# A change to a kernel

A Trainium2 kernel in raw Bass. Each change is traced through the code before it is run; then its result is given, and at the end why.

## The inputs

From the reference program:

~~~python
D_MODEL = 1024
BATCH = 1
SEQ = 256
DEPTH = 2
CHUNK = 64
N_META = 16
N_PAD = CHUNK - N_META
N_MIXERS = 2
RMS_EPS = 1e-6
L2_EPS = 1e-6
GDN_QK_HEADS = 8
GDN_V_HEADS = 16
GDN_HEAD_DIM = 128
GDN_CONV = 4
GDN_KEY_DIM = GDN_QK_HEADS * GDN_HEAD_DIM
GDN_VAL_DIM = GDN_V_HEADS * GDN_HEAD_DIM
GDN_QKV_DIM = 2 * GDN_KEY_DIM + GDN_VAL_DIM
GDN_IN = GDN_QKV_DIM + GDN_VAL_DIM + 2 * GDN_V_HEADS
ML_HEADS = 4
ML_QK_DIM = 128
ML_V_DIM = 256
ML_GATE_CAP = 15.0
ML_QK_TOT = ML_HEADS * ML_QK_DIM
ML_V_TOT = ML_HEADS * ML_V_DIM
ML_IN = 2 * ML_QK_TOT + 2 * ML_V_TOT + 2 * ML_HEADS
FFN_DIM = 2816
FFN_CONV = 3
N_GDN_LAYERS = (DEPTH + 1) // 2
N_ML_LAYERS = DEPTH // 2
CONV_WIDTH = 512
CONV_K = 3
SWA_HEADS = 8
SWA_KV_HEADS = 2
SWA_HEAD_DIM = 64
WINDOW = 128
SWA_BLOCK = 128
GLA_HEADS = 4
GLA_DK = 64
GLA_DV = 128
GLA_GATE_RANK = 16
GLA_GATE_TAU = 16.0
GLA_CHUNK = 64
MLA_HEADS = 4
MLA_Q_RANK = 256
MLA_KV_RANK = 128
MLA_NOPE = 64
MLA_ROPE = 32
MLA_V = 128
MLA_BLOCK = 128
def setup_inputs(seed=0):
    out = dict(first_inputs(seed))
    for name, value in second_inputs(seed + 1).items():
        if name != "x":
            out[name + "_2"] = value
    return out
def setup_inputs(seed=0):
    import zlib
    import numpy as np
    out = dict(_drawn_inputs(seed))
    spreads = {}
    factors = {'ev_sinks_2': 8.0,
     'od_gla_w_gate_2': 3.784,
     'od_gla_b_gate_2': 8.0,
     'od_gla_norm_g_2': 8.0,
     'od_mla_q_norm_g_2': 8.0,
     'od_mla_kv_norm_g_2': 8.0}
    for name, (base, spread) in spreads.items():
        noise = np.random.default_rng([zlib.crc32(name.encode()), seed]).standard_normal(out[name].shape)
        drawn = base * np.exp(spread * noise) if base else spread * noise
        out[name] = __import__('jax').numpy.asarray(drawn.astype(out[name].dtype))
    for name, factor in factors.items():
        out[name] = (out[name] * factor).astype(out[name].dtype)
    return out
~~~

## The kernel

This version passes the check below. Parts that the changes do not touch are left out, as marked.

~~~python
import math
from contextlib import ExitStack
import numpy as np
import concourse.bass as bass
# ... lines 5 to 10 stand in the diff
D = 1024
KC = D // P
N_META, SEQ = 16, 256
T1 = N_META + SEQ
T2 = SEQ
RMS_EPS = L2_EPS = 1e-6
LN_EPS = 1e-5
GK, GV, GD = 8, 16, 128
# ... lines 19 to 22 left out
GATE_CAP = 15.0
FF = 2816
# ... lines 25 to 31 stand in the diff
        self.sem, self.seen, self.key = sem, 0, key
        self.table = table.setdefault(key, {})
        self.loop = None
    def mark(self, name):
        self.seen += 1
        if self.loop:
            self.table[name] = (self.loop[0], self.seen, None, self.loop[1])
        else:
            self.table[name] = (0, self.seen, 0, 1)
        return self.sem, 1
    def repeat(self, times):
        return _Repeat(self, times)
    def at(self, name, i=None):
        if name not in self.table:
            return self.sem, 1
        base, seen, per, times = self.table[name]
        per = self.table[("per", base)] if per is None and ("per", base) in self.table else (per or 0)
        if i is None:
            return self.sem, base + (times - 1) * per + seen
        return self.sem, i * per + (base + seen)
    def before(self, i):
        base = self.table.get("loop_base", 0)
# ... lines 54 to 59 left out
        self.base = s.seen
        s.table["loop_base"] = self.base
        s.loop, s.seen = (self.base, self.times), 0
# ... lines 63 to 66 left out
        s.seen, s.loop = self.base + self.times * s.seen, None
# ... lines 68 to 76 left out
AT, _n = {}, 0
for _name, _cols in PARAMS:
    AT[_name] = (_n, _n + _cols)
# ... lines 80 to 90 left out
PHASES = [("gdn_in", "tiles", 48), ("gdn_out", "wide", 16), ("up0", "tiles", 44), ("down0", "wide", 22),
          ("ml_in", "tiles", 24), ("ml_out", "wide", 8), ("up1", "tiles", 44), ("down1", "wide", 22),
          ("ev_in", "tiles", 18), ("ev_out", "wide", 8), ("up2", "tiles", 44), ("down2", "wide", 22),
          ("od_in", "tiles", 17), ("od_out", "wide", 8), ("up3", "tiles", 44), ("down3", "wide", 22)]
FIRST_BLOCK, _n = {}, 0
for _name, _kind, _count in PHASES:
    FIRST_BLOCK[_name] = _n
    _n += _count
NBLOCKS = _n
COUNT = {n: c for n, _, c in PHASES}
# ... lines 101 to 128 left out
def lay_out(a):
    f = FF
    stream, cols = [], {}
# ... lines 132 to 137 left out
    ev, od = a["ev_w_in_2"][0], a["od_w_in_2"][0]
# ... lines 139 to 154 left out
    stream = np.concatenate(stream, 0)
# ... lines 156 to 190 left out
    mla = np.concatenate([uq.reshape(2, P, 384).transpose(1, 0, 2).reshape(P, -1),
                          swapped.reshape(2, P, 384).transpose(1, 0, 2).reshape(P, -1),
                          ukv[:, :, :64].reshape(P, 256), ukv[:, :, 64:].reshape(P, 512)], 1)
    hs = np.concatenate([a["meta_tokens"], a["x"][0]], 0).T.reshape(KC, P, T1).transpose(1, 0, 2)
    return {name: np.ascontiguousarray(v) for name, v in dict(
        stream=stream, params=params, consts=constants(), mla=mla, hs=hs.reshape(P, -1)).items()}
SHAPES = dict(stream=(NBLOCKS, P, BLOCK), params=(P, NPARAM), consts=(P, NCONST), mla=(P, 2304),
              hs=(P, KC * T1))
def build(nc, stream, params, consts, mla, hs_in, out, table):
    ctx = ExitStack()
    def sb(name, shape):
# ... lines 202 to 219 stand in the diff
        return par[0:rows, lo:lo + n]
    def cn(name, rows=P, lo=0, cols=None):
        a, b = CAT[name]
        return con[0:rows, a + lo:a + lo + cols if cols else b]
    ones, ident = cn("ones"), cn("ident")
    loaded = sem("loaded")
# ... lines 226 to 231 stand in the diff
    stored = sem("stored")
    steps = {}
    def S(phase, engine):
        key = f"{phase}_{engine}"
        if key not in steps:
            steps[key] = Steps(sem(key), table, key)
        return steps[key]
    def sp_stream(sp):
        sp.dma_start(hs[:, :, :], hs_in.rearrange("p (c t) -> p c t", t=T1)).then_inc(hs_loaded, 16)
# ... lines 241 to 264 stand in the diff
                tile(j, i)
        for j in range(n // 8 * 8, n):
# ... lines 267 to 284 stand in the diff
            with pe.Fori(0, 2) as i:
                for k in range(1, 9):
                    rows(k, i)
            for k in range(17, 22):
                rows(k)
        else:
            for k in range(n):
                rows(k)
    NORM = {}
    def pe_sum(pe, name, g, src, engine, T, n=KC, sums="norm"):
# ... lines 295 to 299 left out
    def act_scale(act, name, g, dst, T, count, eps, ready):
        act.wait_ge(*S("norm", "pe").at(name))
        nc.scalar.activation(dst, bank[g % 8][:, 0:T], ACT.Ln, bias=eps, scale=1.0 / count).then_inc(bank_free, 1)
        act.wait_ge(bank_free, 8 + g + 1)
        nc.scalar.activation(dst, dst, ACT.Exp, scale=-0.5).then_inc(*S("norm", "act").mark(f"{name}_scale"))
    def pre_pe(pe, name, g):
        pe_sum(pe, name, g, lambda m: sq[:, m, :], "act", T1)
    def pre_act(act, name, g, ready):
# ... lines 308 to 326 stand in the diff
                dve.wait_ge(block_used, last_block)
            nc.vector.tensor_copy(y[:, m, :], bank[(g - 8 + m) % 8][:, 0:T1]).then_inc(bank_free, 1)
        dve.wait_ge(*S("norm", "act").at(f"{name}_scale"))
        for m in range(KC):
            nc.vector.scalar_tensor_tensor(y[:, m, :], y[:, m, :], pv("norm_w", row * KC + m), rs[:, 1, :],
                                           ALU.mult, ALU.mult).then_inc(*S("norm", "dve").mark(f"{name}_y{m}"))
        for m in range(KC):
# ... lines 334 to 412 stand in the diff
            pe.wait_ge(conv_taken, c if i is None else i * 16 + c)
        return ready
    G, _g = {}, 0
    for name, n in (("pre0", 1), ("gdn_g", 2), ("gdn_in", 48), ("gdn_out", 8), ("post0", 1), ("pre1", 1), ("up0", 44), ("down0", 8),
# ... lines 417 to 419 left out
                    ("od_g", 1), ("od_in", 17), ("od_out", 8), ("lm2", 1), ("lv2", 1), ("up3", 44), ("down3", 8), ("lm3", 1), ("lv3", 1)):
        G[name] = _g
        _g += n
    def used_after(phase):
# ... lines 424 to 430 stand in the diff
    wk = lambda lo, n: work[:, lo:lo + n]
    ktok = wk(0, 512).rearrange("p (c d) -> p c d", c=NCH)
# ... lines 433 to 438 left out
    row = lambda n: wk(2624 + n * T1, T1)[0:GV]
# ... lines 440 to 445 left out
        for n, (lo, m) in enumerate(cols):
# ... lines 447 to 450 left out
    def gdn_gates_act(act):
        g = G["gdn_g"]
        act.wait_ge(*S("gates", "pe").at("gdn0"))
# ... lines 454 to 481 stand in the diff
        mm = nc.tensor.matmul
        pe.wait_ge(bank_free, 8 + G["gdn_out"])
# ... lines 484 to 585 left out
        m, v, a_, pl = S("gdn", "pe"), S("gdn", "dve"), S("gdn", "act"), S("gdn", "pool")
# ... lines 587 to 590 left out
        A(t_row, t_row, ACT.Exp, scale=-1.0).then_inc(*a_.mark("e"))
        A(ea[:, 0:1], pv("gdn_a_log", rows=GV), ACT.Exp).then_inc(*a_.mark("ea"))
        act.wait_ge(*a_.at("e"))
        A(t_row, t_row, ACT.Ln, bias=1.0).then_inc(*a_.mark("softplus"))
# ... lines 595 to 644 left out
    def gdn_dve(dve):
        m, v, a_, pl = S("gdn", "pe"), S("gdn", "dve"), S("gdn", "act"), S("gdn", "pool")
        tt, ts, stt = nc.vector.tensor_tensor, nc.vector.tensor_scalar, nc.vector.scalar_tensor_tensor
# ... lines 648 to 661 left out
        tt(flat(el_tok), bank[4][0:CH, 0:64], flat(G_tok), ALU.subtract).then_inc(*v.mark("el_tok"))
# ... lines 663 to 669 stand in the diff
                ts(H[a][0][0:16], G_row, EYE[0:16, 2 * i + a, :], None, ALU.mult).then_inc(*v.mark(f"selG{a}"))
                ts(H[a][1][0:16], b_row, EYE[0:16, 2 * i + a, :], None, ALU.mult).then_inc(*v.mark(f"sel{a}"))
# ... lines 672 to 719 left out
            for a in range(2):
                h = 2 * i + a
# ... lines 722 to 728 stand in the diff
            for a in range(2):
                pool.wait_ge(*a_.at(f"EG{a}", i))
                nc.gpsimd.tensor_tensor(H[a][6], qn, H[a][2], ALU.mult).then_inc(*pl.mark(f"qd{a}"))
# ... lines 732 to 755 left out
        A(i_row, i_row, ACT.Tanh, scale=1.0 / GATE_CAP).then_inc(*s.mark("i"))
        A(f_row, f_row, ACT.Tanh, scale=1.0 / GATE_CAP).then_inc(*s.mark("tf"))
# ... lines 758 to 760 left out
        A(s_row, s_row, ACT.Exp, scale=-GATE_CAP).then_inc(*s.mark("ef"))
        act.wait_ge(*s.at("ef"))
        A(s_row, s_row, ACT.Ln, bias=1.0).then_inc(*s.mark("lf"))
# ... lines 764 to 774 left out
    def ml_gates_dve(dve):
        s, a_ = S("ml", "dve"), S("ml", "act")
        ts, stt, tt = nc.vector.tensor_scalar, nc.vector.scalar_tensor_tensor, nc.vector.tensor_tensor
# ... lines 778 to 791 left out
    def ml_in_act(act):
        g0, b0 = G["ml_in"], FIRST_BLOCK["ml_in"]
        for turn in range(2):
            with act.Fori(0, (2, 1)[turn]) as i:
                for j in range(8):
# ... lines 797 to 802 stand in the diff
        pe.wait_ge(bank_free, 8 + G["ml_out"])
        pe.wait_ge(*v.at("m"))
        for b, (lo, n) in enumerate(JB):
# ... lines 806 to 841 left out
        m, v, a_, pl = S("ml", "pe"), S("ml", "dve"), S("ml", "act"), S("ml", "pool")
# ... lines 843 to 872 left out
        m, v, a_, pl = S("ml", "pe"), S("ml", "dve"), S("ml", "act"), S("ml", "pool")
        ts, stt, tt = nc.vector.tensor_scalar, nc.vector.scalar_tensor_tensor, nc.vector.tensor_tensor
# ... lines 875 to 911 left out
    X = lambda k: hs[:, k, N_META:T1]
# ... lines 913 to 921 left out
    def ln_act(act, n, which, layer):
# ... lines 923 to 926 left out
        act.wait_ge(bank_free, 8 + g + 1)
        act_scale(act, name + "v", g + 1, rs[:, 0, 0:T2], T2, D, eps_ln, None)
        for m in range(KC):
# ... lines 930 to 935 stand in the diff
        stt = nc.vector.scalar_tensor_tensor
        dve.wait_ge(block_used, last_block)
# ... lines 938 to 940 left out
        for m in range(KC):
            stt(yt(m), bank[g % 8][:, 0:T2], -1.0 / D, yt(m), ALU.mult, ALU.add).then_inc(*st.mark(f"{name}_c{m}"))
        dve.wait_ge(*st.at(f"{name}_c7"))
        nc.vector.memset(rs[:, 1, 0:1], 0.0).then_inc(bank_free, 1)
# ... lines 945 to 964 stand in the diff
        U = len(units)
        for n in range(QB):
            W = 128 * (n + 1)
# ... lines 968 to 991 left out
        m, v, a_ = S(ph, "pe"), S(ph, "dve"), S(ph, "act")
# ... lines 993 to 1006 left out
        m, v, a_ = S(ph, "pe"), S(ph, "dve"), S(ph, "act")
        ts, stt, tt = nc.vector.tensor_scalar, nc.vector.scalar_tensor_tensor, nc.vector.tensor_tensor
# ... lines 1009 to 1042 left out
        m, a_ = S("swa", "pe"), S("swa", "act")
# ... lines 1044 to 1060 left out
    def even_dve(dve):
        v, pl = S("swa", "dve"), S("swa", "pool")
        attn_dve(dve, "swa", 8, 64 ** -0.5, cn("swa_mask"), True)
        for tap in range(3):
            for t in range(4):
# ... lines 1066 to 1070 left out
                else:
                    dve.wait_ge(*v.at(f"z{t}_{tap - 1}"))
# ... lines 1073 to 1083 stand in the diff
    def odd_pe(pe):
        m, v, a_, pl = S("gla", "pe"), S("gla", "dve"), S("gla", "act"), S("gla", "pool")
# ... lines 1086 to 1121 left out
        m, v, a_, pl = S("gla", "pe"), S("gla", "dve"), S("gla", "act"), S("gla", "pool")
# ... lines 1123 to 1131 left out
        A(LB, LB, ACT.Exp, scale=-1.0).then_inc(*a_.mark("e"))
        act.wait_ge(*a_.at("e"))
        A(LB, LB, ACT.Ln, bias=1.0).then_inc(*a_.mark("ln"))
# ... lines 1135 to 1154 left out
        m, v, a_, pl = S("gla", "pe"), S("gla", "dve"), S("gla", "act"), S("gla", "pool")
        ts, stt, tt = nc.vector.tensor_scalar, nc.vector.scalar_tensor_tensor, nc.vector.tensor_tensor
# ... lines 1157 to 1190 left out
        m, v, a_, pl = S("gla", "pe"), S("gla", "dve"), S("gla", "act"), S("gla", "pool")
# ... lines 1192 to 1199 left out
    MLAW = big[:, 24:33, :].rearrange("p a b -> p (a b)")[:, 0:2304]
    def mla_pe(pe):
        m, v, a_ = S("mla", "pe"), S("mla", "dve"), S("mla", "act")
# ... lines 1203 to 1206 left out
        last = mm(bank[4][:, 0:T2], ones, csq[2], start=True, stop=True)
# ... lines 1208 to 1232 left out
        m, v, a_ = S("mla", "pe"), S("mla", "dve"), S("mla", "act")
# ... lines 1234 to 1250 left out
    def mla_dve(dve):
        m, v, a_ = S("mla", "pe"), S("mla", "dve"), S("mla", "act")
        ts, stt, tt = nc.vector.tensor_scalar, nc.vector.scalar_tensor_tensor, nc.vector.tensor_tensor
# ... lines 1254 to 1263 left out
        for h in range(4):
            bk = bank[(0, 5, 6, 7)[h]]
# ... lines 1266 to 1273 left out
    def sp_out(sp):
        o = out.rearrange("p (c t) -> p c t", t=T2)
        for m in range(KC):
            sp.wait_ge(*S("norm", "act").at(f"ln3_x{m}"))
            sp.dma_start(o[:, m, :], X(m)).then_inc(stored, 16)
        sp.wait_ge(stored, 16 * KC)
    eps_1 = con_eps[:, 0:1]
# ... lines 1281 to 1287 stand in the diff
        sp_out(sp)
    @block.gpsimd
    def _(pool):
# ... lines 1291 to 1300 left out
        ffn_pool(pool, 3, G["up3"])
    @block.scalar
    def _(act):
# ... lines 1304 to 1414 stand in the diff
def kernel(**inputs):
# ... lines 1416 to 1418 left out
    for _ in range(2):
# ... lines 1420 to 1426 left out
~~~

## The check

Each version is built for the chip and then run in the instruction-level simulator with its race detector on. The run must end, and the outputs must be finite and agree with the reference within bounds. A version can fail by a data race, a semaphore race, a deadlock, NaN or inf, wrong values, a read of memory that it has not written, or a refusal by the build. The simulator fills memory that was never written with NaN and refuses most reads of bytes that still belong to an earlier tile.

## Change 1, to the kernel above

~~~diff
--- before.py
+++ after.py
@@ -5,6 +5,7 @@
 from concourse import mybir
 from concourse.alu_op_type import AluOpType as ALU
 F32 = mybir.dt.float32
+F32R = mybir.dt.float32r
 ACT = mybir.ActivationFunctionType
 AX = mybir.AxisListType.X
 P = 128
@@ -25,7 +26,9 @@
 FC = FF // P
 ALPHA = 4.0 ** 0.25
 NEG = -1.0e30
-SLOTS = 8
+WORK = 6720
+SLOTS = 4
+AHEAD = 3
 BLOCK = 8 * P
 class Steps:
     def __init__(self, sem, table, key):
@@ -202,18 +205,24 @@
         return ctx.enter_context(nc.sbuf_tensor(name, shape, F32))
     def sem(name):
         return ctx.enter_context(nc.semaphore(name))
-    ring = sb("ring", [P, SLOTS, BLOCK])
+    def shared(name, shape, other, other_shape):
+        with nc.sbuf_tensor(name, shape, F32) as first:
+            pass
+        return first, ctx.enter_context(nc.sbuf_tensor(other, other_shape, F32R))
+    raw = sb("raw", [P, SLOTS, BLOCK])
+    whi = ctx.enter_context(nc.sbuf_tensor("whi", [P, SLOTS, BLOCK], F32R))
+    wlo = ctx.enter_context(nc.sbuf_tensor("wlo", [P, SLOTS, BLOCK], F32R))
     par = sb("par", [P, NPARAM])
     con = sb("con", [P, NCONST])
     hs = sb("hs_sb", [P, KC, T1])
-    xn = sb("xn", [P, KC, T1])
+    xf, xs = shared("xf", [P, 2 * KC, T1], "xs", [P, 2 * KC, T1])
     y = sb("y", [P, KC, T1])
     sq = sb("sq", [P, KC, T1])
     rs = sb("rs", [P, 2, T1])
-    big = sb("big", [P, 48, T1])
-    mix = sb("mix", [P, 16, T1])
+    big, hf = shared("big", [P, 48, T1], "hf", [P, 2 * FC, T1])
+    mix = sb("mix", [P, KC, T1])
     cv = sb("cv", [P, 8, T1])
-    work = sb("work", [P, 10600])
+    work = sb("work", [P, WORK])
     bank = [ctx.enter_context(nc.psum_tensor(f"bank{i}", [P, 512], F32)) for i in range(8)]
     def pv(name, k=0, n=1, rows=P):
         lo = AT[name][0] + k
@@ -226,6 +235,8 @@
     hs_loaded = sem("hs_loaded")
     mla_loaded = sem("mla_loaded")
     block_loaded = [sem(f"block_loaded{s}") for s in range(SLOTS)]
+    hi_split = sem("hi_split")
+    block_split = sem("block_split")
     block_used = sem("block_used")
     bank_free = sem("bank_free")
     conv_taken = sem("conv_taken")
@@ -241,24 +252,48 @@
         sp.dma_start(con[:, :], consts).then_inc(loaded, 16)
         sp.dma_start(par[:, :], params).then_inc(loaded, 16)
         for s in range(SLOTS):
-            sp.dma_start(ring[:, s, :], stream[s]).then_inc(block_loaded[s], 16)
+            sp.dma_start(raw[:, s, :], stream[s]).then_inc(block_loaded[s], 16)
         rounds = NBLOCKS // SLOTS
         with sp.Fori(0, rounds - 1) as r:
             for s in range(SLOTS):
-                sp.wait_ge(block_used, r * SLOTS + (s + 1))
-                sp.dma_start(ring[:, s, :], stream[(r + 1) * SLOTS + s]).then_inc(block_loaded[s], 16)
+                sp.wait_ge(block_split, r * SLOTS + (s + 1))
+                sp.dma_start(raw[:, s, :], stream[(r + 1) * SLOTS + s]).then_inc(block_loaded[s], 16)
         for n in range(rounds * SLOTS, NBLOCKS):
-            sp.wait_ge(block_used, n - SLOTS + 1)
-            sp.dma_start(ring[:, n % SLOTS, :], stream[n]).then_inc(block_loaded[n % SLOTS], 16)
-    def pe_tiles(pe, phase, g0, rhs):
+            sp.wait_ge(block_split, n - SLOTS + 1)
+            sp.dma_start(raw[:, n % SLOTS, :], stream[n]).then_inc(block_loaded[n % SLOTS], 16)
+    def split_hi(act, n, i=0):
+        s = n % SLOTS
+        act.wait_ge(block_loaded[s], i * (16 * 8 // SLOTS) + 16 * (n // SLOTS + 1))
+        if n >= SLOTS:
+            act.wait_ge(block_used, i * 8 + (n - SLOTS + 1))
+        nc.scalar.activation(whi[:, s, :], raw[:, s, :], ACT.Copy).then_inc(hi_split, 1)
+    def split_lo(dve, n, i=0):
+        s = n % SLOTS
+        dve.wait_ge(hi_split, i * 8 + (n + 1))
+        nc.vector.tensor_tensor(wlo[:, s, :], raw[:, s, :], whi[:, s, :].bitcast(F32), ALU.subtract).then_inc(block_split, 1)
+    def split_all(engine, split, phase, lo=0):
+        b0 = FIRST_BLOCK[phase] + AHEAD + lo
+        n = min(COUNT[phase] - lo, NBLOCKS - b0)
+        if n >= 16:
+            with engine.Fori(0, n // 8) as i:
+                for j in range(8):
+                    split(engine, b0 + j, i)
+        for j in range(n // 8 * 8 if n >= 16 else 0, n):
+            split(engine, b0 + j)
+    def three(out_, slot, c, hi, lo, start, stop):
+        w = slice(c * P, (c + 1) * P)
+        nc.tensor.matmul(out_, whi[:, slot, w], hi, start=start, stop=False)
+        nc.tensor.matmul(out_, whi[:, slot, w], lo, start=False, stop=False)
+        return nc.tensor.matmul(out_, wlo[:, slot, w], hi, start=False, stop=stop)
+    def pe_tiles(pe, phase, g0):
         b0, n = FIRST_BLOCK[phase], COUNT[phase]
-        def tile(j, i=0, turn=0):
-            slot, g = (b0 + j) % SLOTS, g0 + j
-            pe.wait_ge(block_loaded[slot], i * 16 + 16 * ((b0 + j) // SLOTS + 1))
+        T = T1 if b0 < FIRST_BLOCK["ev_in"] else T2
+        def tile(j, i=0):
+            g = g0 + j
+            pe.wait_ge(block_split, i * 8 + (b0 + j + 1))
             pe.wait_ge(bank_free, i * 8 + (g + 1))
             for k in range(KC):
-                last = nc.tensor.matmul(rhs_out(g, phase), ring[:, slot, k * P:(k + 1) * P], rhs(k),
-                                        start=(k == 0), stop=(k == KC - 1))
+                last = three(rhs_out(g, phase), (b0 + j) % SLOTS, k, xs[:, k, 0:T], xs[:, KC + k, 0:T], k == 0, k == KC - 1)
             last.then_inc(block_used, 1)
         with pe.Fori(0, n // 8) as i:
             for j in range(8):
@@ -267,18 +302,17 @@
             tile(j)
     def rhs_out(g, phase):
         return bank[g % 8][:, 0:T1 if FIRST_BLOCK[phase] < FIRST_BLOCK["ev_in"] else T2]
-    def pe_wide(pe, phase, g0, rhs, ready):
+    def pe_wide(pe, phase, g0, ready):
         b0, n = FIRST_BLOCK[phase], COUNT[phase]
+        T = T1 if b0 < FIRST_BLOCK["ev_in"] else T2
         pe.wait_ge(bank_free, g0 + 8)
         def rows(k, i=None):
             at = k if i is None else i * 8 + k
-            turn = 0 if i is None else i
-            slot = (b0 + k) % SLOTS
-            pe.wait_ge(block_loaded[slot], turn * 16 + 16 * ((b0 + k) // SLOTS + 1))
+            lo = n + k if i is None else i * 8 + (n + k)
+            pe.wait_ge(block_split, (0 if i is None else i * 8) + (b0 + k + 1))
             ready(pe, k, i)
             for m in range(8):
-                last = nc.tensor.matmul(rhs_out(g0 + m, phase), ring[:, slot, m * P:(m + 1) * P], rhs(at),
-                                        start=(k == 0), stop=(k == n - 1))
+                last = three(rhs_out(g0 + m, phase), (b0 + k) % SLOTS, m, hf[:, at, 0:T], hf[:, lo, 0:T], k == 0, k == n - 1)
             last.then_inc(block_used, 1)
         if n == 22:
             rows(0)
@@ -308,19 +342,40 @@
         for m in range(KC):
             ready(act, m)
             nc.scalar.activation(sq[:, m, :], hs[:, m, :], ACT.Square).then_inc(*S("norm", "act").mark(f"{name}_{m}"))
-        act_scale(act, name, g, rs[:, 0, :], T1, D, RMS_EPS, None)
+        act_scale(act, name, g, rs[:, 0, :], T1, D, eps_1, None)
+        pre_act_hi(act, name)
     def pre_dve(dve, name, row):
-        dve.wait_ge(*S("norm", "act").at(f"{name}_scale"))
-        for m in range(KC):
-            nc.vector.scalar_tensor_tensor(xn[:, m, :], hs[:, m, :], pv("norm_w", row * KC + m), rs[:, 0, :],
-                                           ALU.mult, ALU.mult).then_inc(*S("norm", "dve").mark(f"{name}_x{m}"))
+        st, a_ = S("norm", "dve"), S("norm", "act")
+        dve.wait_ge(*a_.at(f"{name}_scale"))
+        for m in range(KC):
+            nc.vector.scalar_tensor_tensor(y[:, m, :], hs[:, m, :], pv("norm_w", row * KC + m), rs[:, 0, :],
+                                           ALU.mult, ALU.mult).then_inc(*st.mark(f"{name}_x{m}"))
+        for m in range(KC):
+            dve.wait_ge(*a_.at(f"{name}_hi{m}"))
+            nc.vector.tensor_tensor(xs[:, KC + m, :], y[:, m, :], xs[:, m, :].bitcast(F32), ALU.subtract
+                                    ).then_inc(*st.mark(f"{name}_lo{m}"))
+    def pre_act_hi(act, name):
+        for m in range(KC):
+            act.wait_ge(*S("norm", "dve").at(f"{name}_x{m}"))
+            nc.scalar.activation(xs[:, m, :], y[:, m, :], ACT.Copy).then_inc(*S("norm", "act").mark(f"{name}_hi{m}"))
+    def mix_act(act, name, src, n, ready):
+        ready(act)
+        for k in range(n):
+            nc.scalar.activation(hf[:, k, 0:src(k).shape[1]], src(k), ACT.Copy).then_inc(*S("norm", "act").mark(f"{name}_hi{k}"))
+    def mix_dve(dve, name, src, n, ready):
+        ready(dve)
+        for k in range(n):
+            T = src(k).shape[1]
+            dve.wait_ge(*S("norm", "act").at(f"{name}_hi{k}"))
+            nc.vector.tensor_tensor(hf[:, n + k, 0:T], src(k), hf[:, k, 0:T].bitcast(F32), ALU.subtract
+                                    ).then_inc(*S("norm", "dve").mark(f"{name}_lo{k}"))
     def post_pe(pe, name, g):
         pe_sum(pe, name, g, lambda m: sq[:, m, :], "act", T1)
     def post_act(act, name, g):
         for m in range(KC):
             act.wait_ge(bank_free, 8 + g - 8 + m + 1)
             nc.scalar.activation(sq[:, m, :], y[:, m, :], ACT.Square).then_inc(*S("norm", "act").mark(f"{name}_{m}"))
-        act_scale(act, name, g, rs[:, 1, :], T1, D, RMS_EPS, None)
+        act_scale(act, name, g, rs[:, 1, :], T1, D, eps_1, None)
     def post_dve(dve, name, g, row, last_block):
         for m in range(KC):
             if m == 0:
@@ -334,79 +389,95 @@
             dve.wait_ge(*S("norm", "dve").at(f"{name}_y{m}"))
             nc.vector.tensor_tensor(hs[:, m, :], hs[:, m, :], y[:, m, :], ALU.add
                                     ).then_inc(*S("norm", "dve").mark(f"{name}_h{m}"))
-    def conv_pair(dve, steps_, tag, tiles, i, taps, weight, bias, T):
-        for tap in range(taps):
+    def conv_first(act, steps_, tag, tiles, taps, bias):
+        for a, (bk, slot, w) in enumerate(tiles):
+            args = dict(scale=w[:, taps - 1:taps])
+            if bias:
+                args["bias"] = w[:, taps:taps + 1]
+            nc.scalar.activation(cv[:, slot, :], bk[:, 0:T1], ACT.Identity, **args).then_inc(*steps_.mark(f"{tag}{a}"))
+    def conv_rest(dve, steps_, first, tag, tiles, i, taps):
+        for tap in range(1, taps):
             for a, (bk, slot, w) in enumerate(tiles):
-                o = cv[:, slot, 0:T]
-                if tap == 0:
-                    if bias:
-                        ins = nc.vector.tensor_scalar(o, bk[:, 0:T], w[:, taps - 1:taps], w[:, taps:taps + 1], ALU.mult, ALU.add)
-                    else:
-                        ins = nc.vector.tensor_scalar(o, bk[:, 0:T], w[:, taps - 1:taps], None, ALU.mult)
-                else:
-                    dve.wait_ge(*steps_.at(f"{tag}_{tap - 1}{a}", i))
-                    ins = nc.vector.scalar_tensor_tensor(o[:, tap:T], bk[:, 0:T - tap], w[:, taps - 1 - tap:taps - tap],
-                                                         o[:, tap:T], ALU.mult, ALU.add)
-                if tap == taps - 1:
-                    ins.then_inc(bank_free, 1)
+                o = cv[:, slot, :]
+                dve.wait_ge(*(first.at(f"{tag}{a}", i) if tap == 1 else steps_.at(f"{tag}_{tap - 1}{a}", i)))
+                ins = nc.vector.scalar_tensor_tensor(o[:, tap:T1], bk[:, 0:T1 - tap], w[:, taps - 1 - tap:taps - tap],
+                                                     o[:, tap:T1], ALU.mult, ALU.add)
+                if tap == taps - 1 and a == 1:
+                    ins.then_inc(bank_free, 2)
                 else:
                     ins.then_inc(*steps_.mark(f"{tag}_{tap}{a}"))
-    ffn_count = [0]
-    def ffn_dve(dve, f, g0):
-        st = S("ffn", "dve")
-        b0, T = FIRST_BLOCK[f"up{f}"], T1 if f < 2 else T2
-        def pair(j, i, base):
-            tiles = []
-            for a in range(2):
-                if f < 2:
-                    lo = AT[f"ffn{f}"][0]
-                    w = par[:, lo:lo + 176].rearrange("p (t k) -> p t k", k=4)[:, i * 8 + (2 * j + a) if i is not None else base + 2 * j + a, :]
-                else:
-                    w = None
-                tiles.append((bank[(g0 + base + 2 * j + a) % 8], (2 * j + a) % 8, w))
-            t = base + 2 * j
-            ii = 0 if i is None else i
-            dve.wait_ge(block_used, ii * 8 + (b0 + t + 2))
-            dve.wait_ge(conv_taken, ii * 8 + (conv0 + t + 2))
-            if f < 2:
-                conv_pair(dve, st, f"f{f}{'l' if i is not None else 't'}{j}", tiles, i, 3, None, True, T)
-            else:
-                for bk, slot, _ in tiles:
-                    nc.vector.tensor_copy(cv[:, slot, 0:T], bk[:, 0:T]).then_inc(bank_free, 1)
-        conv0 = CONV0[f"up{f}"]
-        with dve.Fori(0, 5) as i, st.repeat(5):
+    CONV0, _c = {}, 0
+    for name, n in (("gdn_in", 32), ("up0", 44), ("up1", 44), ("up2", 44), ("up3", 44)):
+        CONV0[name] = _c
+        _c += n
+    def pairs(engine, pair, steps_=None):
+        with ExitStack() as loop:
+            i = loop.enter_context(engine.Fori(0, 5))
+            if steps_:
+                loop.enter_context(steps_.repeat(5))
             for j in range(4):
                 pair(j, i, 0)
         for j in range(2):
             pair(j, None, 40)
+    def ffn_tiles(f, g0, j, i, base):
+        t = 2 * j + base
+        if f < 2:
+            lo = AT[f"ffn{f}"][0]
+            W = par[:, lo:lo + 176].rearrange("p (t k) -> p t k", k=4)
+            w = [W[:, i * 8 + (t + a) if i is not None else t + a, :] for a in range(2)]
+        else:
+            w = [None] * 2
+        return [(bank[(g0 + t + a) % 8], 2 * j + a, w[a]) for a in range(2)]
     def ffn_act(act, f, g0):
-        T, st = T1 if f < 2 else T2, S("ffn", "act")
-        def pair(j, ii, base):
-            act.wait_ge(bank_free, ii * 8 + (8 + g0 + base + 2 * j + 1))
-            o = cv[:, (2 * j) % 8, 0:T]
-            nc.scalar.activation(o, o, ACT.Silu).then_inc(*st.mark(f"silu{f}_{base}_{j}"))
-        with act.Fori(0, 5) as i, st.repeat(5):
-            for j in range(4):
-                pair(j, i, 0)
-        for j in range(2):
-            pair(j, 0, 40)
+        st, b0, c0 = S("ffn", "act"), FIRST_BLOCK[f"up{f}"], CONV0[f"up{f}"]
+        def pair(j, i, base):
+            t, ii = base + 2 * j, 0 if i is None else i
+            tiles = ffn_tiles(f, g0, j, i, base)
+            act.wait_ge(block_used, ii * 8 + (b0 + t + 2))
+            act.wait_ge(conv_taken, ii * 8 + (c0 + t + 2))
+            if f < 2:
+                conv_first(act, st, f"f{f}_{base}_{j}", tiles, 3, True)
+                split_hi(act, b0 + t + AHEAD, ii)
+                split_hi(act, b0 + t + AHEAD + 1, ii)
+                act.wait_ge(bank_free, ii * 8 + (8 + g0 + t + 2))
+                o = cv[:, 2 * j, :]
+                nc.scalar.activation(o, o, ACT.Silu).then_inc(*st.mark(f"silu{f}_{base}_{j}"))
+            else:
+                nc.scalar.activation(cv[:, 2 * j, 0:T2], tiles[0][0][:, 0:T2], ACT.Silu).then_inc(*st.mark(f"silu{f}_{base}_{j}"))
+                split_hi(act, b0 + t + AHEAD, ii)
+                split_hi(act, b0 + t + AHEAD + 1, ii)
+        pairs(act, pair, st)
+    def ffn_dve(dve, f, g0):
+        st, b0 = S("ffn", "dve"), FIRST_BLOCK[f"up{f}"]
+        def pair(j, i, base):
+            t, ii = base + 2 * j, 0 if i is None else i
+            tiles = ffn_tiles(f, g0, j, i, base)
+            if f < 2:
+                conv_rest(dve, st, S("ffn", "act"), f"f{f}_{base}_{j}", tiles, i, 3)
+            else:
+                dve.wait_ge(*S("ffn", "act").at(f"silu{f}_{base}_{j}", i))
+                nc.vector.tensor_tensor(cv[:, 2 * j + 1, 0:T2], cv[:, 2 * j, 0:T2], tiles[1][0][:, 0:T2], ALU.mult).then_inc(bank_free, 2)
+            split_lo(dve, b0 + t + AHEAD, ii)
+            split_lo(dve, b0 + t + AHEAD + 1, ii)
+        pairs(dve, pair, st)
     def ffn_pool(pool, f, g0):
-        T, st = T1 if f < 2 else T2, S("ffn", "act")
+        st, T = S("ffn", "pool"), T1 if f < 2 else T2
         def pair(j, i, base):
             ii = 0 if i is None else i
-            pool.wait_ge(*st.at(f"silu{f}_{base}_{j}", i))
-            pool.wait_ge(bank_free, ii * 8 + (8 + g0 + base + 2 * j + 2))
-            o = big[:, i * 4 + j if i is not None else base // 2 + j, 0:T]
-            nc.gpsimd.tensor_tensor(o, cv[:, 2 * j, 0:T], cv[:, 2 * j + 1, 0:T], ALU.mult).then_inc(conv_taken, 2)
-        with pool.Fori(0, 5) as i:
-            for j in range(4):
-                pair(j, i, 0)
-        for j in range(2):
-            pair(j, None, 40)
-    CONV0, _c = {}, 0
-    for name, n in (("gdn_in", 48), ("up0", 44), ("up1", 44), ("up2", 44), ("up3", 44)):
-        CONV0[name] = _c
-        _c += n
+            k = base // 2 + j
+            h = cv[:, 2 * j + 1, 0:T]
+            hi = hf[:, k if i is None else i * 4 + k, 0:T]
+            lo = hf[:, FC + k if i is None else i * 4 + (FC + k), 0:T]
+            if f < 2:
+                pool.wait_ge(*S("ffn", "act").at(f"silu{f}_{base}_{j}", i))
+                nc.gpsimd.tensor_tensor(h, cv[:, 2 * j, 0:T], h, ALU.mult).then_inc(*st.mark(f"h{f}_{base}_{j}"))
+                pool.wait_ge(*st.at(f"h{f}_{base}_{j}", i))
+            else:
+                pool.wait_ge(bank_free, ii * 8 + (8 + g0 + base + 2 * j + 2))
+            nc.gpsimd.tensor_copy(hi, h).then_inc(*st.mark(f"hi{f}_{base}_{j}"))
+            pool.wait_ge(*st.at(f"hi{f}_{base}_{j}", i))
+            nc.gpsimd.tensor_tensor(lo, h, hi.bitcast(F32), ALU.subtract).then_inc(conv_taken, 2)
+        pairs(pool, pair, st)
     def ffn_ready(f):
         def ready(pe, k, i):
             c = 8 + CONV0[f"up{f}"] + 2 * (k + 1)
@@ -424,7 +495,7 @@
         return FIRST_BLOCK[phase] + COUNT[phase]
     ch = lambda ap: ap.rearrange("p (c t) -> p c t", c=NCH)
     H = [[buf[:, s, :] for s in range(KC)] for buf in (y, sq)]
-    TT, UU, X1 = ([xn[:, a * 4 + s, :] for a in range(2)] for s in range(3))
+    TT, UU, X1 = ([xf[:, a * 4 + s, :] for a in range(2)] for s in range(3))
     qn, kn, kk, kq = (cv[:, s, :] for s in range(4))
     vst = [cv[:, 4, :], cv[:, 5, :]]
     qss, kss = cv[:, 6, :], cv[:, 7, :]
@@ -454,28 +525,36 @@
         nc.scalar.activation(b_row, bank[g % 8][0:GV, 0:T1], ACT.Sigmoid).then_inc(bank_free, 1)
         act.wait_ge(*S("gates", "pe").at("gdn1"))
         nc.scalar.activation(u_row, bank[(g + 1) % 8][0:GV, 0:T1], ACT.Identity, bias=pv("gdn_dt", rows=GV)).then_inc(bank_free, 1)
-    def gdn_in_dve(dve):
-        st, g0, b0, c0 = S("gin", "dve"), G["gdn_in"], FIRST_BLOCK["gdn_in"], CONV0["gdn_in"]
+    def gdn_in_tiles(j, i):
         lo = AT["gdn_conv"][0]
         W = par[:, lo:lo + 128].rearrange("p (t k) -> p t k", k=4)
+        return [(bank[(G["gdn_in"] + 2 * j + a) % 8], 2 * j + a, W[:, i * 8 + (2 * j + a), :]) for a in range(2)]
+    def gdn_in_dve(dve):
+        st, g0, b0 = S("gin", "dve"), G["gdn_in"], FIRST_BLOCK["gdn_in"]
         dve.wait_ge(bank_free, 8 + g0)
         with dve.Fori(0, 4) as i, st.repeat(4):
             for j in range(4):
-                dve.wait_ge(block_used, i * 8 + (b0 + 2 * j + 2))
-                dve.wait_ge(conv_taken, i * 8 + (c0 + 2 * j + 2))
-                tiles = [(bank[(g0 + 2 * j + a) % 8], 2 * j + a, W[:, i * 8 + (2 * j + a), :]) for a in range(2)]
-                conv_pair(dve, st, f"c{j}", tiles, i, 4, None, False, T1)
-        with dve.Fori(0, 2) as i:
+                conv_rest(dve, st, S("gin", "act"), f"c{j}", gdn_in_tiles(j, i), i, 4)
+                split_lo(dve, b0 + 2 * j + AHEAD, i)
+                split_lo(dve, b0 + 2 * j + AHEAD + 1, i)
+        split_all(dve, split_lo, "gdn_in", 32)
+    def gdn_in_act(act):
+        st, g0, b0, c0 = S("gin", "act"), G["gdn_in"], FIRST_BLOCK["gdn_in"], CONV0["gdn_in"]
+        with act.Fori(0, 4) as i, st.repeat(4):
+            for j in range(4):
+                act.wait_ge(block_used, i * 8 + (b0 + 2 * j + 2))
+                act.wait_ge(conv_taken, i * 8 + (c0 + 2 * j + 2))
+                conv_first(act, st, f"c{j}", gdn_in_tiles(j, i), 4, False)
+                split_hi(act, b0 + 2 * j + AHEAD, i)
+                split_hi(act, b0 + 2 * j + AHEAD + 1, i)
+                act.wait_ge(bank_free, i * 8 + (8 + g0 + 2 * j + 2))
+                for a in range(2):
+                    nc.scalar.activation(big[:, i * 8 + (2 * j + a), :], cv[:, 2 * j + a, :], ACT.Silu).then_inc(conv_taken, 1)
+        with act.Fori(0, 2) as i:
             for j in range(8):
-                dve.wait_ge(block_used, i * 8 + (b0 + 32 + j + 1))
-                dve.wait_ge(conv_taken, i * 8 + (c0 + 32 + j + 1))
-                nc.vector.tensor_copy(cv[:, j, :], bank[(g0 + j) % 8][:, 0:T1]).then_inc(bank_free, 1)
-    def gdn_in_act(act):
-        g0 = G["gdn_in"]
-        with act.Fori(0, 6) as i:
-            for j in range(8):
-                act.wait_ge(bank_free, i * 8 + (8 + g0 + j + 1))
-                nc.scalar.activation(big[:, i * 8 + j, :], cv[:, j, :], ACT.Silu).then_inc(conv_taken, 1)
+                act.wait_ge(block_used, i * 8 + (b0 + 32 + j + 1))
+                nc.scalar.activation(big[:, i * 8 + (32 + j), :], bank[(g0 + 32 + j) % 8][:, 0:T1], ACT.Silu).then_inc(bank_free, 1)
+                split_hi(act, b0 + 32 + j + AHEAD, i)
     def gdn_pe(pe):
         m, v, a_ = S("gdn", "pe"), S("gdn", "dve"), S("gdn", "act")
         pl = S("gdn", "pool")
@@ -663,7 +742,7 @@
         dve.wait_ge(*a_.at("eG"))
         stt(flat(nbe_tok), flat(nbe_tok), -1.0, flat(b_tok), ALU.mult, ALU.mult).then_inc(*v.mark("nbe"))
         with dve.Fori(0, GK) as i, v.repeat(GK):
-            dve.wait_ge(conv_taken, 8 + 48)
+            dve.wait_ge(bank_free, 8 + G["gdn_out"])
             tt(qss, big[:, i, :], big[:, i, :], ALU.mult).then_inc(*v.mark("sq_q"))
             tt(kss, big[:, i + 8, :], big[:, i + 8, :], ALU.mult).then_inc(*v.mark("squares"))
             for a in range(2):
@@ -722,7 +801,7 @@
                 dve.wait_ge(*a_.at(f"or{a}", i))
                 tt(H[a][7], bank[(4, 7)[a]][:, 0:T1], H[a][3], ALU.mult).then_inc(*v.mark(f"on{a}"))
                 dve.wait_ge(*v.at(f"on{a}", i))
-                stt(mix[:, h, :], H[a][7], pv("gdn_norm"), big[:, h + 32, :], ALU.mult, ALU.mult).then_inc(*v.mark(f"o{a}"))
+                stt(big[:, h + 32, :], H[a][7], pv("gdn_norm"), big[:, h + 32, :], ALU.mult, ALU.mult).then_inc(*v.mark(f"o{a}"))
     def gdn_pool(pool):
         m, v, a_, pl = S("gdn", "pe"), S("gdn", "dve"), S("gdn", "act"), S("gdn", "pool")
         with pool.Fori(0, GK) as i, pl.repeat(GK):
@@ -797,6 +876,7 @@
                     act.wait_ge(block_used, i * 8 + (b0 + 16 * turn + j + 1))
                     nc.scalar.activation(big[:, i * 8 + (16 * turn + j), :], bank[(g0 + j) % 8][:, 0:T1],
                                          (ACT.Copy, ACT.Sigmoid)[turn]).then_inc(bank_free, 1)
+                    split_hi(act, b0 + 16 * turn + j + AHEAD, i)
     def ml_pe(pe):
         m, v, a_, pl = S("ml", "pe"), S("ml", "dve"), S("ml", "act"), S("ml", "pool")
         mm = nc.tensor.matmul
@@ -930,6 +1010,18 @@
             act.wait_ge(*S("norm", "dve").at(f"{name}_g{m}"))
             nc.scalar.activation(X(m), yt(m), ACT.Identity, bias=pv(which, (2 * layer + 1) * KC + m)
                                  ).then_inc(*S("norm", "act").mark(f"{name}_x{m}"))
+        if n < 3:
+            x_act(act, name)
+    def x_act(act, name):
+        for m in range(KC):
+            if name != "b2":
+                act.wait_ge(*S("norm", "act").at(f"{name}_x{m}"))
+            nc.scalar.activation(xs[:, m, 0:T2], X(m), ACT.Copy).then_inc(*S("norm", "act").mark(f"{name}_hi{m}"))
+    def x_dve(dve, name):
+        for m in range(KC):
+            dve.wait_ge(*S("norm", "act").at(f"{name}_hi{m}"))
+            nc.vector.tensor_tensor(xs[:, KC + m, 0:T2], X(m), xs[:, m, 0:T2].bitcast(F32), ALU.subtract
+                                    ).then_inc(*S("norm", "dve").mark(f"{name}_lo{m}"))
     def ln_dve(dve, n, which, layer, last_block):
         name, g = f"ln{n}", G[f"lm{n}"]
         st = S("norm", "dve")
@@ -945,20 +1037,24 @@
         dve.wait_ge(*S("norm", "act").at(f"{name}v_scale"))
         for m in range(KC):
             stt(yt(m), yt(m), pv(which, 2 * layer * KC + m), rs[:, 0, 0:T2], ALU.mult, ALU.mult).then_inc(*st.mark(f"{name}_g{m}"))
+        if n < 3:
+            x_dve(dve, name)
     def in_act(act, phase, kinds):
         g0, b0 = G[phase], FIRST_BLOCK[phase]
         for t, (fn, scale) in enumerate(kinds):
             act.wait_ge(block_used, b0 + t + 1)
             nc.scalar.activation(big[:, t, 0:T2], bank[(g0 + t) % 8][:, 0:T2], fn, scale=scale).then_inc(bank_free, 1)
+            split_hi(act, b0 + t + AHEAD)
     QB = 2
     probs = work[:, 0:2048]
     ptr = work[:, 2048:4096]
     st8 = lambda k: work[:, 4096 + 8 * k:4104 + 8 * k]
     qrot = [work[0:96, 4160 + h * T2:4160 + (h + 1) * T2] for h in range(4)]
     krot = [work[0:96, 5184 + h * T2:5184 + (h + 1) * T2] for h in range(4)]
-    vmla = work[:, 6208:7232].rearrange("p (b d) -> p b d", b=2)
-    vswa = work[:, 7232:7488].rearrange("p (b d) -> p b d", b=2)
-    krr, tmp96 = work[0:96, 7488:7744], work[0:96, 7744:8000]
+    spare = big[:, 18:24, :].rearrange("p a b -> p (a b)")
+    vmla = spare[:, 0:1024].rearrange("p (b d) -> p b d", b=2)
+    vswa = spare[:, 1024:1280].rearrange("p (b d) -> p b d", b=2)
+    krr, tmp96 = work[0:96, 6208:6464], work[0:96, 6464:6720]
     def attn_pe(pe, ph, units, vtok, width, slots):
         m, v, a_ = S(ph, "pe"), S(ph, "dve"), S(ph, "act")
         mm = nc.tensor.matmul
@@ -1073,11 +1169,12 @@
                     nc.vector.scalar_tensor_tensor(o[:, tap:], z[:, 0:T2 - tap], w, o[:, tap:], ALU.mult, ALU.add
                                                    ).then_inc(*v.mark(f"z{t}_{tap}"))
     GR, NG = 16, T2 // 16
-    LA, LB, RR = (xn[:, 2 * s:2 * s + 2, 0:T2] for s in range(3))
-    QG = xn[:, 6:8, 0:T2]
+    LA, LB, RR = (xf[:, 2 * s:2 * s + 2, 0:T2] for s in range(3))
+    QG = xf[:, 6:8, 0:T2]
     KG = [y[:, 2 * s:2 * s + 2, 0:T2] for s in range(4)]
-    gp = [work[:, 8000 + h * 384:8384 + h * 384] for h in range(4)]
-    vg = work[:, 9536:10560].rearrange("p (b d) -> p b d", b=2)
+    last_tiles = big[:, 33:48, :].rearrange("p a b -> p (a b)")
+    gp = [last_tiles[:, h * 384:384 + h * 384] for h in range(4)]
+    vg = last_tiles[:, 1536:2560].rearrange("p (b d) -> p b d", b=2)
     go = [sq[:, h, 0:T2] for h in range(4)]
     gs = [sq[:, 4 + h, 0:T2] for h in range(4)]
     glow = cv[0:16, 0, 0:T2]
@@ -1281,7 +1378,17 @@
     eps_q = con_eps[:, 1:2]
     eps_ln = con_eps[:, 2:3]
     block = ctx.enter_context(nc.Block())
-    xk = lambda k: xn[:, k, :]
+    xk = lambda k: y[:, k, :]
+    def mix_ready(name):
+        return lambda pe, k, i: pe.wait_ge(*S("norm", "dve").at(f"{name}_lo{k}"))
+    def even_done(e):
+        e.wait_ge(*S("swa", "pool").at("y3"))
+        e.wait_ge(*S("swa", "act").at("out1"))
+    def odd_done(e):
+        e.wait_ge(*S("gla", "dve").at("o3"))
+        e.wait_ge(*S("mla", "act").at("out1"))
+    mix1 = lambda k: mix[:, k, :]
+    mix2 = lambda k: mix[:, k, 0:T2]
     @block.sync
     def _(sp):
         sp_stream(sp)
@@ -1304,111 +1411,140 @@
         act.wait_ge(hs_loaded, 16)
         act.wait_ge(loaded, 32)
         act.wait_ge(*S("init", "pool").at("epsq"))
+        for n in range(AHEAD):
+            split_hi(act, n)
         pre_act(act, "pre0", G["pre0"], lambda act, m: None)
         gdn_gates_act(act)
         gdn_in_act(act)
         gdn_act(act)
+        mix_act(act, "gdn", lambda k: big[:, 32 + k, :], 16, lambda e: e.wait_ge(*S("gdn", "dve").at("o1")))
+        split_all(act, split_hi, "gdn_out")
         post_act(act, "post0", G["post0"])
         pre_act(act, "pre1", G["pre1"], lambda act, m: act.wait_ge(*S("norm", "dve").at(f"post0_h{m}")))
         ffn_act(act, 0, G["up0"])
+        split_all(act, split_hi, "down0")
         post_act(act, "post1", G["post1"])
         pre_act(act, "pre2", G["pre2"], lambda act, m: act.wait_ge(*S("norm", "dve").at(f"post1_h{m}")))
         ml_gates_act(act)
         ml_in_act(act)
         ml_act(act)
+        mix_act(act, "ml", mix1, 8, lambda e: e.wait_ge(*S("ml", "dve").at("o31")))
+        split_all(act, split_hi, "ml_out")
         post_act(act, "post2", G["post2"])
         pre_act(act, "pre3", G["pre3"], lambda act, m: act.wait_ge(*S("norm", "dve").at(f"post2_h{m}")))
         ffn_act(act, 1, G["up1"])
+        split_all(act, split_hi, "down1")
         post_act(act, "post3", G["post3"])
         act.wait_ge(*S("norm", "dve").at("post3_h7"))
         act.dma_start(MLAW, mla).then_inc(mla_loaded, 16)
+        x_act(act, "b2")
         in_act(act, "ev_in", [(ACT.Copy, 1.0)] * 18)
         even_act(act)
+        mix_act(act, "ev", mix2, 8, even_done)
+        split_all(act, split_hi, "ev_out")
         ln_act(act, 0, "ln_mix", 0)
         ffn_act(act, 2, G["up2"])
+        split_all(act, split_hi, "down2")
         ln_act(act, 1, "ln_ffn", 0)
         odd_gate_act(act)
         in_act(act, "od_in", [(ACT.Copy, 0.125)] * 2 + [(ACT.Copy, 1.0)] * 6 + [(ACT.Silu, 1.0)] * 4 + [(ACT.Copy, 1.0)] * 5)
         odd_act(act)
+        mix_act(act, "od", mix2, 8, odd_done)
+        split_all(act, split_hi, "od_out")
         ln_act(act, 2, "ln_mix", 1)
         ffn_act(act, 3, G["up3"])
+        split_all(act, split_hi, "down3")
         ln_act(act, 3, "ln_ffn", 1)
     @block.vector
     def _(dve):
         nc.vector.memset(rs[:, 0, 0:1], 0.0).then_inc(bank_free, 8)
         nc.vector.memset(rs[:, 1, 0:1], 0.0).then_inc(conv_taken, 8)
         dve.wait_ge(loaded, 32)
+        for n in range(AHEAD):
+            split_lo(dve, n)
         pre_dve(dve, "pre0", 0)
         gdn_in_dve(dve)
         gdn_dve(dve)
+        mix_dve(dve, "gdn", lambda k: big[:, 32 + k, :], 16, lambda e: e.wait_ge(*S("gdn", "dve").at("o1")))
+        split_all(dve, split_lo, "gdn_out")
         post_dve(dve, "post0", G["post0"], 1, used_after("gdn_out"))
         pre_dve(dve, "pre1", 2)
         ffn_dve(dve, 0, G["up0"])
+        split_all(dve, split_lo, "down0")
         post_dve(dve, "post1", G["post1"], 3, used_after("down0"))
         pre_dve(dve, "pre2", 4)
         ml_gates_dve(dve)
+        split_all(dve, split_lo, "ml_in")
         ml_dve(dve)
+        mix_dve(dve, "ml", mix1, 8, lambda e: e.wait_ge(*S("ml", "dve").at("o31")))
+        split_all(dve, split_lo, "ml_out")
         post_dve(dve, "post2", G["post2"], 5, used_after("ml_out"))
         pre_dve(dve, "pre3", 6)
         ffn_dve(dve, 1, G["up1"])
+        split_all(dve, split_lo, "down1")
         post_dve(dve, "post3", G["post3"], 7, used_after("down1"))
+        x_dve(dve, "b2")
+        split_all(dve, split_lo, "ev_in")
         even_dve(dve)
+        mix_dve(dve, "ev", mix2, 8, even_done)
+        split_all(dve, split_lo, "ev_out")
         ln_dve(dve, 0, "ln_mix", 0, used_after("ev_out"))
         ffn_dve(dve, 2, G["up2"])
+        split_all(dve, split_lo, "down2")
         ln_dve(dve, 1, "ln_ffn", 0, used_after("down2"))
+        split_all(dve, split_lo, "od_in")
         odd_dve(dve)
+        mix_dve(dve, "od", mix2, 8, odd_done)
+        split_all(dve, split_lo, "od_out")
         ln_dve(dve, 2, "ln_mix", 1, used_after("od_out"))
         ffn_dve(dve, 3, G["up3"])
+        split_all(dve, split_lo, "down3")
         ln_dve(dve, 3, "ln_ffn", 1, used_after("down3"))
     @block.tensor
     def _(pe):
         pe.wait_ge(loaded, 32)
         pre_pe(pe, "pre0", G["pre0"])
-        pe.wait_ge(*S("norm", "dve").at("pre0_x7"))
+        pe.wait_ge(*S("norm", "dve").at("pre0_lo7"))
         gates_pe(pe, "gdn", G["gdn_g"], ((0, 16), (16, 16)), "gdn_gates", 32, T1, xk)
-        pe_tiles(pe, "gdn_in", G["gdn_in"], xk)
+        pe_tiles(pe, "gdn_in", G["gdn_in"])
         gdn_pe(pe)
-        pe_wide(pe, "gdn_out", G["gdn_out"], lambda k: mix[:, k, :], lambda pe, k, i: None)
+        pe_wide(pe, "gdn_out", G["gdn_out"], mix_ready("gdn"))
         post_pe(pe, "post0", G["post0"])
         pre_pe(pe, "pre1", G["pre1"])
-        pe.wait_ge(*S("norm", "dve").at("pre1_x7"))
-        pe_tiles(pe, "up0", G["up0"], xk)
-        pe_wide(pe, "down0", G["down0"], lambda k: big[:, k, :], ffn_ready(0))
+        pe.wait_ge(*S("norm", "dve").at("pre1_lo7"))
+        pe_tiles(pe, "up0", G["up0"])
+        pe_wide(pe, "down0", G["down0"], ffn_ready(0))
         post_pe(pe, "post1", G["post1"])
         pre_pe(pe, "pre2", G["pre2"])
-        pe.wait_ge(*S("norm", "dve").at("pre2_x7"))
+        pe.wait_ge(*S("norm", "dve").at("pre2_lo7"))
         gates_pe(pe, "ml", G["ml_g"], ((0, 4), (4, 4)), "ml_gates", 8, T1, xk)
-        pe_tiles(pe, "ml_in", G["ml_in"], xk)
+        pe_tiles(pe, "ml_in", G["ml_in"])
         ml_pe(pe)
-        pe.wait_ge(*S("ml", "dve").at("o31"))
-        pe_wide(pe, "ml_out", G["ml_out"], lambda k: mix[:, k, :], lambda pe, k, i: None)
+        pe_wide(pe, "ml_out", G["ml_out"], mix_ready("ml"))
         post_pe(pe, "post2", G["post2"])
         pre_pe(pe, "pre3", G["pre3"])
-        pe.wait_ge(*S("norm", "dve").at("pre3_x7"))
-        pe_tiles(pe, "up1", G["up1"], xk)
-        pe_wide(pe, "down1", G["down1"], lambda k: big[:, k, :], ffn_ready(1))
+        pe.wait_ge(*S("norm", "dve").at("pre3_lo7"))
+        pe_tiles(pe, "up1", G["up1"])
+        pe_wide(pe, "down1", G["down1"], ffn_ready(1))
         post_pe(pe, "post3", G["post3"])
-        pe.wait_ge(*S("norm", "dve").at("post3_h7"))
-        pe_tiles(pe, "ev_in", G["ev_in"], X)
+        pe.wait_ge(*S("norm", "dve").at("b2_lo7"))
+        pe_tiles(pe, "ev_in", G["ev_in"])
         even_pe(pe)
-        pe.wait_ge(*S("swa", "pool").at("y3"))
-        pe.wait_ge(*S("swa", "act").at("out1"))
-        pe_wide(pe, "ev_out", G["ev_out"], lambda k: mix[:, k, 0:T2], lambda pe, k, i: None)
+        pe_wide(pe, "ev_out", G["ev_out"], mix_ready("ev"))
         ln_pe(pe, 0)
-        pe.wait_ge(*S("norm", "act").at("ln0_x7"))
-        pe_tiles(pe, "up2", G["up2"], X)
-        pe_wide(pe, "down2", G["down2"], lambda k: big[:, k, 0:T2], ffn_ready(2))
+        pe.wait_ge(*S("norm", "dve").at("ln0_lo7"))
+        pe_tiles(pe, "up2", G["up2"])
+        pe_wide(pe, "down2", G["down2"], ffn_ready(2))
         ln_pe(pe, 1)
-        pe.wait_ge(*S("norm", "act").at("ln1_x7"))
+        pe.wait_ge(*S("norm", "dve").at("ln1_lo7"))
         gates_pe(pe, "od", G["od_g"], ((0, 16),), "g_low", 16, T2, X)
-        pe_tiles(pe, "od_in", G["od_in"], X)
+        pe_tiles(pe, "od_in", G["od_in"])
         odd_pe(pe)
-        pe.wait_ge(*S("gla", "dve").at("o3"))
-        pe_wide(pe, "od_out", G["od_out"], lambda k: mix[:, k, 0:T2], lambda pe, k, i: None)
+        pe_wide(pe, "od_out", G["od_out"], mix_ready("od"))
         ln_pe(pe, 2)
-        pe.wait_ge(*S("norm", "act").at("ln2_x7"))
-        pe_tiles(pe, "up3", G["up3"], X)
-        pe_wide(pe, "down3", G["down3"], lambda k: big[:, k, 0:T2], ffn_ready(3))
+        pe.wait_ge(*S("norm", "dve").at("ln2_lo7"))
+        pe_tiles(pe, "up3", G["up3"])
+        pe_wide(pe, "down3", G["down3"], ffn_ready(3))
         ln_pe(pe, 3)
     ctx.close()
 INPUTS = ["stream", "params", "consts", "mla", "hs"]
~~~

### Trace

Step 1. The hunks in order.
- F32R is added.
- WORK is 6720 (was 10600), SLOTS 4 (was 8), AHEAD 3.
- `shared` frees a first tensor and allocates a second in its place. `ring` becomes `raw`, `whi`, `wlo`; `xn` becomes `xf`/`xs`; `big` is paired with `hf`; `mix` shrinks to KC tiles.
- `hi_split` and `block_split` are new semaphores; the refill waits on `block_split`.
- `three` issues three matmuls per product. `pe_tiles` and `pe_wide` read `xs` and `hf`.
- The norms write `y`, then the hi and lo halves of `xs`; `mix_act`/`mix_dve` fill `hf`.
- Conv tap 0 moves to ACT. FFN output goes to `hf` in two halves.
- GDN output goes to `big[:, h + 32]`; `vmla`, `vswa`, `gp`, `vg` move into `big`.
- The engine programs gain split calls and new waits.

Step 2. Space. Printed tensors before: 32768 (ring) + 8704 (hs) + 8704 (xn) + 17408 (y, sq) + 2176 + 52224 (big) + 17408 (mix) + 8704 (cv) + 42400 (work) = 190496 bytes. After: 49152 + 8704 + 17408 + 17408 + 2176 + 47872 (hf, if it takes big's base) + 8704 + 8704 + 26880 = 187008. It does not grow on that reading, so space is no threat.

Step 3. What does `shared` overlay? `big` holds 48 tiles, `hf` holds 2 * 22 = 44, each of 272 fp32. `big` is released before `hf` is allocated, so at a common base `hf[:, k]` is `big[:, k]`, and tiles 44 to 47 of `big` may lie under the next tensor, `mix`. Is that harmful? `big` 44 to 47 is written only by the last gdn_in trip (`i * 8 + (32 + j)`, i=1, j=4..7) and read up to `mix_act`/`mix_dve` "gdn". The printed GDN store now avoids `mix`; its next printed users belong to the ML layer. `last_tiles` reaches 2560 / 272, so tile 42 at most. No clash is visible.

Step 4. Split ring counts. The phases sum to 411 blocks; rounds = 102, with a remainder of 3. `split_hi` of block n waits `block_loaded` for 16 * (n // 4 + 1), and 32 more per trip, which is two loads per slot per eight blocks. Reloading waits `block_split`, incremented by the DVE instruction that follows ACT's read through `hi_split`. For n=3 at trip i=1 the code skips the `block_used` wait, though block 11 reuses block 7's slot and needs 8. ACT waited just before for `i * 8 + (b0 + 2 * j + 2)` = 10, which covers it.

Step 5. Do the split ranges join? Initial 0..2; GDN pairs 3..34; then 35..50 by both engines; gdn_out 51..66; up0 67..110; down0 111..132; ml_in 133..156; ml_out 157..164. For down3, b0 = 392 and n = min(22, 19) = 19, giving 392..410. Every block is split once by each engine.

Step 6. Could PE starve? At pair t ACT waits `block_used` t+2 and then splits t+3 and t+4; PE already has t+2. Block t+4 needs use count t+1. `split_lo` follows `conv_rest`, which waits only on ACT's `conv_first`, issued before the splits. The chain advances. In ML, `split_all(dve, split_lo, "ml_in")` stands after `ml_gates_dve`, whose printed handles are only the dve and act steps, so no PE wait from `ml_pe` is shown there.

Step 7. `bank_free` in conv: the second tile of a pair adds 2, after both tiles' last taps on VectorE's FIFO queue. The total stays one per bank. ACT starts adding for tile 32 only after waiting `bank_free` at 8 + g0 + 32, so the two incrementers do not overlap. `conv_taken` gains 32 in GDN, matching `("gdn_in", 32)`.

Step 8. Operands. `whi`, `wlo`, `xs` and `hf` are written as F32R by ACT, DVE or Pool and read by matmuls as F32R; subtractions use F32 bitcasts. In `ffn_pool` Pool touches only SBUF: `cv` and `hf`. For f >= 2 DVE's product takes one PSUM input and one SBUF input, within the one-PSUM-input limit of the Trainium skill's PSUM page. `eps_1` is read after the wait on "epsq"; its value is in unseen lines.

Step 9. `xf` against `xs`: `LB` sits in tiles 2 and 3. Its printed operations belong to the GLA steps, after PE products that follow `od_in`; the exact lines are left out. GDN's `TT`, `UU` and `X1` are likewise used after gdn_in.

Step 10. What else lives in `big` while `hf` is being filled? `MLAW = big[:, 24:33, :]` is unchanged. The load is also unchanged: after `post3_h7`, `act.dma_start(MLAW, mla).then_inc(mla_loaded, 16)`, before `ev_in`. Its reader is `mla_pe`, in the odd layer. Between them runs `ffn_pool(pool, 2, ...)`. Formerly that wrote `big[:, 0..21]` only. Now `lo = hf[:, FC + k if i is None else i * 4 + (FC + k), 0:T]`. At i=0, j=0 the lo tile is 22; j=1, 23; j=2, 24, which is MLAW's first tile. At i=2, j=2 it is 32, MLAW's last. At the tail k=21 it is 43. So every one of the nine MLAW tiles has columns 0:256 overwritten.

Step 11. Is the DMA write ordered before those Pool writes? Pool waits `bank_free` and its own `hi` step there. Those lead back to DVE, ACT and PE work issued after the DMA was started. Starting is not landing: the Trainium skill's DMA page says only the full count of the completion semaphore shows that the data has landed. No printed line of the even layer or FFN 2 waits on `mla_loaded`, and the even layer has no need of these weights; the left-out waits presumably sit in the MLA code. So the DMA's write to tile 24 and Pool's write of `lo` there have no order between them.

Step 12. Consequence in values: even with the DMA long finished, nothing reloads MLAW afterwards. On a chip `mla_pe` would take FFN 2's low halves for the MLA up-projections, giving finite but wrong results. This second face of the same fault comes later than the first.

Step 13. The remaining overlays. `spare` is tiles 18 to 23, clear of ev_in's 0..17 and of MLAW at 24. `mix_act` for "ev" and "od" uses `hf` 0..15, after `even_done` and `odd_done`. `gp` and `vg` start at tile 33, beyond MLAW, and are written after `down2`. These close.

Step 14. Weighing. The deciding fault is that FFN 2's lo half in `hf[:, 24..32]` lands on the MLA weights loaded earlier into the same bytes. First met is the unordered pair, the ACT-issued DMA into MLAW against Pool's subtract, which a race detector should report during FFN 2. If an unseen wait orders them, the weights would still be lost before the odd layer. The forecast is a data race.

Verdict before the run: it fails with a data race (chance of passing: 5 in 100).

### Result

The version failed with a data race.

~~~text
RaceCondition: Single-core race (core 0)
WRITE(hf) without proper synchronization with prior op WRITE(big) that updates mla_loaded to 16, but this WRITE only waited on mla_loaded >= 0. The prior op is SDMA packets on HWDGE queue of Activation (qActDynamicHW) engines 0,1,2,3,4,5,6,7,8,9,10,11,12,13,14,15 (#0 on engine 0).
Prior Instruction I-2563 : ACT DMACopy wait:S[norm_dve]>=152 out=[dt.float32@big_set+6528:[[13056, 128], [1, 2304]]] in=[dt.float32@mla_set:[[2304, 128], [1, 2304]]] queue=qActDynamicHW mode=Copy oob_is_err=True cce_op=AluOpType.bypass single_packet=False ant_dge_precooked=True  update:S[mla_loaded]+=16
Current Instruction I-586 :  PL TensorTensor out=[dt.float32r@hf_set:R[Pool_tmp_593][[11968, 128], [1, 256]]] in=[dt.float32@cv_set+1360:[[2176, 128], [1, 256]], dt.float32@hf_set:R[Pool_tmp_581][[11968, 128], [1, 256]]] op=AluOpType.subtract  update:S[conv_taken]+=2
~~~

## Trying a fix

Steps 10 to 12 found it: I-2563 is the `MLAW` load (`big` from 6528), I-586 Pool's `lo` subtract into `hf`, with `mla_loaded` unwaited. A wait alone leaves the weights overwritten; the load must follow `down2`'s last read, so it moves past it.

~~~diff
--- before.py
+++ after.py
@@ -1437,5 +1437,4 @@
         post_act(act, "post3", G["post3"])
         act.wait_ge(*S("norm", "dve").at("post3_h7"))
-        act.dma_start(MLAW, mla).then_inc(mla_loaded, 16)
         x_act(act, "b2")
         in_act(act, "ev_in", [(ACT.Copy, 1.0)] * 18)
@@ -1447,4 +1446,6 @@
         split_all(act, split_hi, "down2")
         ln_act(act, 1, "ln_ffn", 0)
+        act.wait_ge(block_used, used_after("down2"))
+        act.dma_start(MLAW, mla).then_inc(mla_loaded, 16)
         odd_gate_act(act)
         in_act(act, "od_in", [(ACT.Copy, 0.125)] * 2 + [(ACT.Copy, 1.0)] * 6 + [(ACT.Silu, 1.0)] * 4 + [(ACT.Copy, 1.0)] * 5)
~~~

`block_used` at the end of `down2` follows every read of FFN 2's halves, and through `conv_taken` every Pool write. The load then fills tiles 24 to 32, clear of `od_in`'s 0 to 16, `spare` and `gp`. No block count or space changes. The wait for `mla_loaded` likely stands in the MLA code. The risk is a hidden fault in the odd layer, whose left-out lines now use `xf` and `last_tiles` in shared memory. Chance of passing: 68 in 100.

The patched version passed the check.

The pass confirms that the load issued after `down2` has no unordered use that the check sees, and that the outputs agree; the patched version was not run on a chip. It cures the fault. It gives up the load's overlap with the even layer and FFN 2. By the printed lines the same two lines could stand before `ln_act(act, 1, "ln_ffn", 0)`; that place was not run. The forecast's "likely" for the `mla_loaded` wait rests on left-out lines. The two hunks ran only together.

## Why change 1 failed

The deciding rule comes from the Trainium skill's DMA page: only the full count of the completion semaphore shows that a DMA's data has landed. It covers the order; an aliased range also needs its preload to come after the last foreign write before its reader and the last read of what was written there by then.

Before the change neither mattered here, since `ffn_pool` wrote only `big` tiles 0 to 21. A wait on `mla_loaded` in Pool would have ordered the pair and still lost the weights.

On the printed code a chip would meet the fault too: no printed line reloads `MLAW`, so a landed load is overwritten in tiles 24 to 32 and the odd layer gets wrong weights (not run).

The trace in hindsight. The forecast was right, by the right cause. Steps 10 and 11 decided it, and the first low half to reach the weights is tile 24, at i=0, j=2.

Step 3 is false in "`big` 44 to 47 is written only by the last gdn_in trip": the GDN store `stt(big[:, h + 32, :]` also writes them, with h from 12 to 15. The conclusion about `mix` does not depend on it. Step 6 is false in that `conv_rest` "waits only on ACT's `conv_first`": from tap 2 on it waits on VectorE's own earlier tap, which does not break the chain. Step 13 gives `mix_act` tiles 0..15 of `hf`; with n = 8 it writes 0..7 and `mix_dve` writes 8..15, still clear of `MLAW`.

The other numbers recount: 190496, 187008, 411 blocks, 102 rounds, 392 to 410, tiles 24, 32 and 43.

The result settles that no printed or unseen wait ordered the pair. Steps 3, 6, 8, 9 and 13 leaned on left-out lines. The overwritten weights of step 12 are gone from the patched version, which loads after `down2`.

To carry over. When a buffer is widened over an aliased range, list every preload that lives in that range between its load and its reader, and recompute the tiles that each writer in between now reaches. Here the FFN's new low half started at tile 22 and ran through weights at 24 to 32.
